# A change to a kernel

A Trainium2 kernel in Tile for eight cores. Each change is traced through the code before it is run; then its result is given, and at the end why.

## The inputs

From the reference program:

~~~python
D_MODEL = 1024
BATCH = 1
SEQ = 512
DEPTH = 2
MIX_WIDTH = D_MODEL
CONV_WIDTH = MIX_WIDTH // 2
ATT_WIDTH = MIX_WIDTH - CONV_WIDTH
HEAD_DIM = 64
N_ATT_HEADS = ATT_WIDTH // HEAD_DIM
N_CONV_GROUPS = CONV_WIDTH // HEAD_DIM
CONV_K = 3
N_MEM = 256
N_XHEADS = 4
XHEAD_DIM = D_MODEL // N_XHEADS
D_FF = 2816
Q_BLOCK = 128
EPS = 1e-6
IN_COLS = 3 * CONV_WIDTH + 3 * ATT_WIDTH + N_ATT_HEADS
SPLITS = [CONV_WIDTH, 2 * CONV_WIDTH, 3 * CONV_WIDTH,
          3 * CONV_WIDTH + ATT_WIDTH, 3 * CONV_WIDTH + 2 * ATT_WIDTH,
          3 * CONV_WIDTH + 3 * ATT_WIDTH]
kernel_name = "hybrid_conv_fox_macaron_memxattn"
_drawn_inputs = setup_float32
def setup_float32(seed: int = 0) -> dict:
    key = jax.random.key(0)
    ks = jax.random.split(key, 24)
    f32 = jnp.float32
    def w(k, shape, fan_in):
        return jax.random.normal(k, shape, f32) * (fan_in ** -0.5)
    def gain(k, shape):
        return 1.0 + 0.1 * jax.random.normal(k, shape, f32)
    return {
        "x": jax.random.normal(ks[0], (BATCH, SEQ, D_MODEL), f32),
        "mem": jax.random.normal(ks[1], (BATCH, N_MEM, D_MODEL), f32),
        "g_ffn1": gain(ks[2], (DEPTH, D_MODEL)),
        "w_ffn1_gu": w(ks[3], (DEPTH, D_MODEL, 2 * D_FF), D_MODEL),
        "w_ffn1_down": w(ks[4], (DEPTH, D_FF, D_MODEL), D_FF),
        "g_mix": gain(ks[5], (DEPTH, D_MODEL)),
        "w_mix_in": w(ks[6], (DEPTH, D_MODEL, IN_COLS), D_MODEL),
        "w_conv": w(ks[7], (DEPTH, CONV_K, CONV_WIDTH), CONV_K),
        "b_f": 2.0 + 0.5 * jax.random.normal(ks[8], (DEPTH, N_ATT_HEADS), f32),
        "g_conv_out": gain(ks[9], (DEPTH, CONV_WIDTH)),
        "g_att_out": gain(ks[10], (DEPTH, ATT_WIDTH)),
        "w_mix_out": w(ks[11], (DEPTH, MIX_WIDTH, D_MODEL), MIX_WIDTH),
        "g_xattn": gain(ks[12], (DEPTH, D_MODEL)),
        "g_mem": gain(ks[13], (DEPTH, D_MODEL)),
        "w_xq": w(ks[14], (DEPTH, D_MODEL, D_MODEL), D_MODEL),
        "w_xkv": w(ks[15], (DEPTH, D_MODEL, 2 * D_MODEL), D_MODEL),
        "w_xo": w(ks[16], (DEPTH, D_MODEL, D_MODEL), D_MODEL),
        "g_ffn2": gain(ks[17], (DEPTH, D_MODEL)),
        "w_ffn2_gu": w(ks[18], (DEPTH, D_MODEL, 2 * D_FF), D_MODEL),
        "w_ffn2_down": w(ks[19], (DEPTH, D_FF, D_MODEL), D_FF),
        "g_final": gain(ks[20], (D_MODEL,)),
    }
def setup_float32(seed=0):
    import zlib
    import numpy as np
    out = dict(_drawn_inputs(seed))
    spreads = {}
    factors = {'g_xattn': 5.229, 'g_mem': 3.328}
    for name, (base, spread) in spreads.items():
        noise = np.random.default_rng([zlib.crc32(name.encode()), seed]).standard_normal(out[name].shape)
        drawn = base * np.exp(spread * noise) if base else spread * noise
        out[name] = __import__('jax').numpy.asarray(drawn.astype(out[name].dtype))
    for name, factor in factors.items():
        out[name] = (out[name] * factor).astype(out[name].dtype)
    return out
def setup_inputs():
    return {k: jnp.asarray(v).astype(jnp.bfloat16) for k, v in setup_float32(0).items()}
~~~

## The kernel

This version passes the check below. Parts that the changes do not touch are left out, as marked.

~~~python
import concourse.bass as bass
import concourse.tile as tile
from concourse import mybir
ACT = mybir.ActivationFunctionType
ALU = mybir.AluOpType
AX = mybir.AxisListType
F32 = mybir.dt.float32
I32 = mybir.dt.int32
BF = mybir.dt.bfloat16
H16 = mybir.dt.float16
GROUP = [list(range(8))]
EPS = 1e-6
# ... lines 13 to 15 left out
def input_shard_spec():
    gain = (None, ALL8)
    return {
        "x": (None, None, ALL8),
        "mem": (None, None, ALL8),
        "g_ffn1": gain,
        "g_mem": gain,
# ... lines 23 to 32 left out
        "w_xq": (None, None, HEAD4),
        "w_xo": (None, None, ALL8),
    }
def kernel(tc, ins, outs):
    Kernel(tc, tc.nc, ins, outs[0]).build()
# ... lines 38 to 47 stand in the diff
            d.users.append((self, lat))
# ... lines 49 to 55 stand in the diff
        return t
    def issue(self):
        for t in reversed(self.tasks):
            t.tail = sum(d for _, d in t.steps) + max((lat + u.tail for u, lat in t.users), default=0.0)
        clock, todo = {}, list(self.tasks)
        waiting = {t.index: len(t.deps) for t in todo}
        ready = [t for t in todo if not t.deps]
        while ready:
            best = None
            for t in ready:
                if t.alloc and self.slots["att" if t.alloc == "acc" else t.alloc] < (3 if t.alloc == "acc" else 1):
                    continue
                at = max((d.end + lat for d, lat in t.deps), default=0.0)
                if t.steps:
                    at = max(at, clock.get(t.steps[0][0], 0.0))
                key = (round(at, 2), t.bulk, -t.tail - LEAD * (t.stream == 0))
                if best is None or key < best[0]:
                    best = key, t, at
# ... lines 74 to 79 stand in the diff
            if t.alloc:
                self.slots["att" if t.alloc == "acc" else t.alloc] -= 1
            if t.free:
                self.slots["att" if t.free == "acc" else t.free] += 1
            t.fn()
            ready.remove(t)
            for u, _ in t.users:
                waiting[u.index] -= 1
                if not waiting[u.index]:
                    ready.append(u)
class Kernel:
    def __init__(self, tc, nc, ins, out):
        self.tc, self.nc, self.ins, self.out = tc, nc, ins, out
    def build(self):
        tc, nc = self.tc, self.nc
        ET = mybir.EngineType
        with (
            tc.sbuf_pool(name="const", bufs=1) as self.cst,
            tc.sbuf_pool(name="wts", bufs=1) as self.wp,
            tc.sbuf_pool(name="xch", bufs=1) as self.xp,
# ... lines 100 to 107 stand in the diff
                tc.collective(replica_groups=GROUP, shared_outs=[t[:] for t in self.shared], sems=NSEM) as self.cc,
                tc.manual_schedule(engines={ET.PE, ET.Activation, ET.DVE, ET.Pool, ET.SP}),
            ):
                self.nsem = 0
                self.graph()
    def graph(self):
        self.plan = Plan({"mm": 3, "att": 5})
        self.task = self.plan.task
        self.loads_second()
        st = [self.start(s) for s in range(2)]
        for l in range(2):
            st = [self.ffn(s, l, 1, st[s], 4 + l) for s in range(2)]
# ... lines 120 to 128 stand in the diff
            self.finish(s, st[s])
        self.plan.issue()
    def mm(self):
        return self.pp.tile([128, 512], F32, name="mm", tag="mm", bufs=3)
    def acc(self):
        return self.pp.tile([128, 512], F32, name="acc", tag="att", bufs=5)
    def att(self):
        return self.pp.tile([128, 512], F32, name="att", tag="att", bufs=5)
    def buffers(self):
        self.shared = []
        def buf(shape, dtype, name):
            t = self.xp.tile(shape, dtype, name=name, tag=name, bufs=1)
            self.shared.append(t)
            return t
        self.xd = [buf([128, 8, 256], H16, f"xd{s}") for s in range(2)]
        self.hd = [buf([128, 22, 256], H16, f"hd{s}") for s in range(2)]
        self.yd = [[buf([128, 4, 256], H16, f"yd{s}{i}") for i in range(2)] for s in range(2)]
        self.od = [buf([128, 8, 2, 128], H16, f"od{s}") for s in range(2)]
        self.fd = [buf([128, 2, 8, 128], H16, f"fd{s}") for s in range(2)]
        self.md = [buf([128, 8, 256], H16, f"md{l}") for l in range(2)]
        self.ss = {(n, s): buf([128, 8, 2], F32, f"ss_{n}{s}") for n in "xca" for s in range(2)}
        self.ssm = buf([128, 8, 2], F32, "ss_m")
        w = self.wp
        self.gu = [w.tile([128, 2, 8, 352], BF, name=f"gu{b}") for b in range(2)]
        self.dn = [w.tile([128, 22, 128], BF, name=f"dn{b}") for b in range(2)]
        self.wi = w.tile([128, 8, 6, 64], BF, name="wi")
        self.wf = w.tile([128, 8, 1], BF, name="wf")
        self.wmo = w.tile([128, 2, 4, 128], BF, name="wmo")
        self.wq = w.tile([128, 8, 256], BF, name="wq")
        self.wxo = w.tile([128, 8, 128], BF, name="wxo")
        self.wkv = [w.tile([128, 2, 8, 256], BF, name=f"wkv{b}") for b in range(2)]
    def constants(self):
        nc, cst = self.nc, self.cst
        self.idf = cst.tile([128, 128], F32, name="idf")
# ... lines 163 to 177 left out
        self.one_h = cst.tile([128, 128], H16, name="one_h")
        nc.vector.memset(self.one_h[:], 1.0)
        self.g = cst.tile([128, 13], F32, name="g_f32")
        nc.vector.tensor_copy(self.g[:, 0:4], self.gbf[:, 0:4])
        maskf = cst.tile([128, 128], F32, name="maskf")
# ... lines 183 to 187 left out
        self.mask = cst.tile([128, 128], BF, name="mask")
        nc.gpsimd.tensor_copy(self.mask[:], maskf[:])
        self.upper = cst.tile([128, 128], F32, name="upper")
# ... lines 191 to 195 left out
        self.onesf = cst.tile([128, 128], F32, name="onesf")
        nc.gpsimd.memset(self.onesf[:], 1.0)
        self.qsc = cst.tile([128, 1], F32, name="qsc")
# ... lines 199 to 201 left out
        for l in range(2):
            t = cst.tile([128, 514], H16, name=f"ub{l}")
            nc.gpsimd.memset(t[:], 0.0)
            self.ub.append(t)
        self.sqy = {}
        for s in range(2):
            for n in ("c", "a"):
                t = self.cst.tile([128, 256], BF, name=f"sqy_{n}{s}")
                nc.gpsimd.memset(t[:], 0.0)
                self.sqy[n, s] = t
# ... lines 212 to 222 stand in the diff
        self.last_load, self.loads, self.W = None, [], {}
        self.load_ffn(0, 1, (), flight=9)
        self.ld_small = self.load_small()
# ... lines 226 to 233 stand in the diff
        self.wcb = cst.tile([64, 2, 3], BF, name="wc_bf")
        self.wc = cst.tile([64, 2, 3], F32, name="wc")
        self.gq = cst.tile([128, 13], F32, name="gq")
        self.taps = cst.tile([128, 2, 3, 128], BF, name="taps")
        nc.gpsimd.memset(self.taps[:], 0.0)
        self.bfb = cst.tile([128, 2], BF, name="bfr")
        self.bfr = cst.tile([128, 2], F32, name="bfr32")
        def fn():
            for i, n in enumerate(("g_mix", "g_xattn", "g_ffn2")):
                nc.sync.dma_start(out=g[:, 4 + 2 * i:6 + 2 * i], in_=ins[n].rearrange("l p -> p l"))
            nc.sync.dma_start(out=g[0:64, 10:12], in_=ins["g_conv_out"].rearrange("l p -> p l"))
            nc.sync.dma_start(out=g[64:128, 10:12], in_=ins["g_att_out"].rearrange("l p -> p l"))
            nc.sync.dma_start(out=g[:, 12:13], in_=ins["g_final"].rearrange("(p o) -> p o", o=1))
            for l in range(2):
                nc.sync.dma_start(out=self.wcb[:, l, :], in_=ins["w_conv"][l, :, :].rearrange("t p -> p t"))
                nc.sync.dma_start(out=self.bfb[:, l:l + 1], in_=ins["b_f"][l, bass.ds(self.pid, 1)].partition_broadcast(128))
        def conv():
            nc.vector.tensor_copy(self.g[:, 4:13], g[:, 4:13])
            nc.vector.tensor_scalar(self.gq[:], self.g[:], 0.25, None, op0=ALU.mult)
            nc.vector.tensor_copy(self.wc[:], self.wcb[:])
            nc.vector.tensor_copy(self.bfr[:], self.bfb[:])
        def taps():
            for l in range(2):
                for k in range(3):
                    nc.gpsimd.tensor_scalar(self.taps[0:64, l, k, 0:64], self.idb[0:64, 0:64], self.wc[:, l, k:k + 1], None, op0=ALU.mult)
# ... lines 259 to 265 stand in the diff
        box = []
        def fn():
            one = self.nc.sync.dma_start(out=out, in_=in_)
            box.append(one)
            if before is not None:
                self.tc.add_manual_dep(
                    one.ins, before[1][0].ins.name,
                    mybir.DependencyInfo(mybir.DependencyClass.Sync, mybir.DependencyReason.DATA), reason="pace",
                )
        t = self.task(fn, ("SP", 0.1), ("DMA", dma), deps=[*deps, self.last_load and (self.last_load, -9.0), before and before[0]], lat=1.9)
        self.loads.append((t, box))
        self.last_load = t
        return t
    def load_ffn(self, l, which, deps, flight=2):
        ins = self.ins
        gu_d, dn_d = ins[f"w_ffn{which}_gu"], ins[f"w_ffn{which}_down"]
        b = (2 * l + which - 1) % 2
        gu, dn = self.gu[b], self.dn[b]
        for i in range(2):
            for k2 in range(4):
                t = self.load(
                    gu[:, i, 2 * k2:2 * k2 + 2, :],
# ... lines 288 to 293 stand in the diff
            t = self.load(
                dn[:, 8 * j:8 * j + n, :].rearrange("p q c -> p (q c)"),
                rows[:, 128 * j:128 * j + w, :].rearrange("r (p q) c -> r p (q c)", p=16), 0.1 * n, deps, flight)
        self.W["dn", l, which] = dn, t
    def load_mix(self, l, deps):
        ins, pid = self.ins, self.pid
        w = ins["w_mix_in"]
        self.load(self.wf[:], w[l, :, bass.ds(pid + 3072, 1)].rearrange("(k p) c -> p k c", p=128), 0.45, deps)
        for slot, src in enumerate((1, 3, 2, 4, 0, 5)):
            t = self.load(self.wi[:, :, slot, :], w[l, :, bass.ds(pid * 64 + 512 * src, 64)].rearrange("(k p) c -> p k c", p=128), 0.73, deps)
        self.W["mix", l] = t
        for i in range(2):
            t = self.load(self.wmo[:, i, :, :], ins["w_mix_out"][l, 512 * i:512 * i + 512, :].rearrange("(p q) c -> p q c", q=4), 0.39, deps)
        self.W["mo", l] = t
    def load_x(self, l, deps):
        ins = self.ins
        for k in range(0, 8, 4):
            t = self.load(self.wq[:, k:k + 4, :], ins["w_xq"][l, 128 * k:128 * k + 512, :].rearrange("(k p) c -> p k c", p=128), 0.78, deps)
        self.W["xq", l] = t
        for k in range(0, 8, 4):
            t = self.load(self.wxo[:, k:k + 4, :], ins["w_xo"][l, 128 * k:128 * k + 512, :].rearrange("(k p) c -> p k c", p=128), 0.73, deps)
        self.W["xo", l] = t
    def load_kv(self, l, deps):
        ins = self.ins
        head = self.nc.s_assert_within((self.pid >> 1) * 256, 0, 768)
        for i in range(2):
            for k in range(0, 8, 2):
                t = self.load(
                    self.wkv[l][:, i, k:k + 2, :],
                    ins["w_xkv"][l, 128 * k:128 * k + 256, bass.ds(head + 1024 * i, 256)].rearrange("(k p) c -> p k c", p=128), 0.39, deps)
        self.W["kv", l] = t
    def memory_in(self, after):
        nc, task = self.nc, self.task
        st = self.mem = {}
        def tr():
            st["ps"] = ps = self.pp.tile([128, 256], BF, name="tp", tag="att", bufs=5)
            for i in range(2):
                nc.tensor.transpose(ps[:, 128 * i:128 * i + 128], self.mo[:, i, :], self.idb[:])
        def sq():
            st["sq"] = q = self.sb.tile([128, 256], BF, name="sq", tag="sqm", bufs=1)
            nc.scalar.activation(q[:], st["ps"][:], ACT.Square)
        def msg(l):
            st[l] = m = self.sb.tile([128, 256], H16, name="msg", tag="msgm", bufs=2)
            nc.vector.tensor_scalar(m[:], st["ps"][:], self.g[:, 2 + l:3 + l], None, op0=ALU.mult)
        t = task(tr, ("PE", 0.2), alloc="att")
        a = task(sq, ("ACT", 0.31), deps=[t])
        ms = [task(lambda l=l: msg(l), ("DVE", 0.34), deps=[t]) for l in range(2)]
        done = task(lambda: None, deps=[a, *ms], free="att", lat=0.0)
        arr = self.send_sumsq(lambda: st["sq"], self.mean, self.ssm, [done], after)
# ... lines 343 to 349 stand in the diff
        def kmm(d, k0):
            if k0 == 0:
                kv["ps", d] = self.mm()
            for k in range(k0, k0 + 4):
                nc.tensor.matmul(kv["ps", d][:, 0:256], wkv[:, 0, k, 128 * d:128 * d + 128], md[:, k, :], start=k == 0, stop=k == 7)
        def kev(d):
            if d == 0:
                kv["K"] = self.xp.tile([128, 2, 256], H16, name="K", tag="K", bufs=2)
            nc.vector.tensor_mul(kv["K"][:, d, :], kv["ps", d][:, 0:256], st["rowsm"][:])
        def vmm(m, k0):
            if k0 == 0:
                kv["ps", 2 + m] = self.mm()
            for k in range(k0, k0 + 4):
                nc.tensor.matmul(kv["ps", 2 + m][:, 0:256], md[:, k, 128 * m:128 * m + 128], wkv[:, 1, k, :], start=k == 0, stop=k == 7)
        def vev(m):
            if m == 0:
                kv["V"] = self.xp.tile([128, 2, 256], H16, name="V", tag="V", bufs=2)
            nc.scalar.activation(kv["V"][:, m, :], kv["ps", 2 + m][:, 0:256], ACT.Copy, scale=st["rm"][:, m:m + 1])
# ... lines 368 to 374 stand in the diff
    def send(self, args, dma, deps, repeat="R p f -> S p R f", **kw):
        def fn():
            dst, src = args()
            sem = self.cc.sems[self.nsem]
# ... lines 379 to 385 stand in the diff
            st["ps"] = ps = self.att()
            q = sq()
            for i in range(2):
                nc.tensor.matmul(ps[:, i:i + 1], q[:, 128 * i:128 * i + 128], lhs[:], start=True, stop=True)
        def ev():
            st["sm"] = sm = self.sb.tile([128, 2], F32, name="ssm", tag="ssm", bufs=6)
            nc.vector.tensor_scalar(sm[:], st["ps"][:, 0:2], EPS / 8, None, op0=ALU.add)
        t = self.task(mm, ("PE", 0.06), deps=deps, alloc="att")
        t = self.task(ev, ("DVE", 0.07), deps=[t], free="att")
        return self.send(lambda: (ss[:], st["sm"][:]), 0.02, [t, *after], "R p t -> S p R t")
    def rstd_rows(self, ss, st, key, deps, want_rows=True, want_r=True):
        nc, task = self.nc, self.task
# ... lines 398 to 407 left out
        def mm():
            st["psr" + key] = ps = self.att()
            for i in range(2):
                nc.tensor.matmul(ps[:, 128 * i:128 * i + 128], st["h" + key][:, i:i + 1].to_broadcast([128, 128]), self.idh[:], start=True, stop=True)
        def ev():
            st["rows" + key] = rows = self.sb.tile([128, 256], F32, name="rows" + key, tag="rows" + key, bufs=2 if key in "ac" else 1)
            nc.scalar.copy(rows[:], st["psr" + key][:, 0:256])
        t = task(red, ("DVE", 0.09), deps=deps)
        r = task(pw, ("POOL", 0.66), deps=[t])
        if not want_rows:
            return r, None
        t = task(half, ("DVE", 0.07), deps=[r]) if want_r else r
        t = task(mm, ("PE", 0.13), deps=[t], alloc="att")
        return r, task(ev, ("ACT", 0.26), deps=[t], free="att", lat=0.2)
    def scaled_x(self, s, st, key, gcol, t):
# ... lines 423 to 429 stand in the diff
        def sq():
            st["sq"] = q = self.sb.tile([128, 256], BF, name="sq", tag=f"sq{s}", bufs=2)
            nc.scalar.activation(q[:], st["x"][:], ACT.Square)
        xd = self.xd[s]
        a = self.send(lambda: (xd[:], st["msg"][:]), 1.46, [m])
# ... lines 435 to 441 left out
        return self.sb.tile([128, 256], F32, name="xr", tag=f"xr{s}", bufs=2)
    def start(self, s):
        STREAM[0] = s
        nc, task, st = self.nc, self.task, {}
        def tr():
            st["ps"] = ps = self.pp.tile([128, 256], BF, name="tp", tag="att", bufs=5)
            for i in range(2):
                nc.tensor.transpose(ps[:, 128 * i:128 * i + 128], self.xo[:, 2 * s + i, :], self.idb[:])
        def ev():
            st["x"] = self.new_x(s)
            nc.vector.tensor_copy(st["x"][:], st["ps"][:])
        def msg():
            nc.scalar.activation(self.new_msg(s, st)[:], st["ps"][:], ACT.Copy, scale=self.g[:, 0:1])
        t = task(tr, ("PE", 0.2), alloc="att")
        m = task(msg, ("ACT", 0.31), deps=[t])
        t = task(ev, ("DVE", 0.34), deps=[t])
        task(lambda: None, deps=[m, t], free="att", lat=0.0)
        if s:
            m = task(lambda: None, deps=[m, (self.W["gu", 0, 1][1], -1.0)], lat=0.0)
        return (st, *self.send_x(s, st, m, t))
    def ffn(self, s, l, which, state, gcol):
        STREAM[0] = s
        nc, task = self.nc, self.task
        st, arrived, summed = state
        gu, lgu = self.W["gu", l, which]
        dn, ldn = self.W["dn", l, which]
        xd, hd = self.xd[s], self.hd[s]
        _, rows = self.rstd_rows(self.ss["x", s], st, f"x{s}", [summed], want_r=False)
        def up(j, w, h, k0):
            if k0 == 0:
                st["ps", j, h] = self.mm()
            ps = st["ps", j, h]
# ... lines 474 to 483 stand in the diff
            nc.vector.tensor_mul(zu[:w], st["z", j][:w], st["ps", j, 1][:w, 0:256])
        def hidden(j, w):
            st["hid", j] = hid = self.sb.tile([128, 256], H16, name="hid", tag="hid", bufs=4)
            nc.vector.scalar_tensor_tensor(hid[:w], st["th", j][:w], 1.0, st["zu", j][:w], op0=ALU.add, op1=ALU.mult)
# ... lines 488 to 492 left out
        def scaled():
            st["dx"] = dx = self.sb.tile([128, 256], F32, name="dx", tag="dx", bufs=2)
            nc.vector.tensor_mul(dx[:], st["acc"][:, 0:256], st[f"rowsx{s}"][:])
        def residual():
# ... lines 497 to 512 stand in the diff
                "R (p q) f -> S (R p) q f", sizes={"p": 16}))
        t, self.hid_sent = None, arr[-1]
        for j in range(3):
            for i in range(8 * j, min(8 * j + 8, 22), 4):
                q = min(4, 22 - i)
                t = task(lambda i=i, q=q: down(i, q), ("PE", 0.131 * q), deps=[arr[j], ldn, t and (t, 0.0)], alloc="acc" if i == 0 else None, bulk=1)
        self.gu_done = [*self.gu_done, ups[-1]] if s else [ups[-1]]
        self.dn_done = [*self.dn_done, t] if s else [t]
        def message():
            nc.vector.scalar_tensor_tensor(self.new_msg(s, st)[:], st["dx"][:], g025, st["xg"][:], op0=ALU.mult, op1=ALU.add)
        t = sc = task(scaled, ("DVE", 0.34), deps=[t], free="acc")
        msg = None
        if gcol is not None:
            g025 = self.gq[:, gcol:gcol + 1]
            xg = self.scaled_x(s, st, "x", self.g[:, gcol:gcol + 1], st["xt"])
            msg = task(message, ("DVE", 0.4), deps=[t, xg])
        t = task(residual, ("DVE", 0.34), deps=[t, xg if gcol is not None else None])
        if s == 1:
            if (l, which) == (0, 1):
                self.load_ffn(1, 1, self.gu_done + self.dn_done)
            elif (l, which) == (0, 2):
                self.load_ffn(1, 2, self.gu_done + self.dn_done)
        if gcol is None:
            return st, sc, t
        return (st, *self.send_x(s, st, msg, t))
    def mix(self, l, states):
        nc = self.nc
        m = {}
        def shared():
            m["cn"] = self.sb.tile([128, 4], F32, name="cn", tag="cn", bufs=2)
            m["ka"] = self.sb.tile([128, 512], H16, name="ka", tag="ka", bufs=2)
            m["vt"] = self.sb.tile([128, 4, 128], H16, name="vt", tag="vt", bufs=2)
# ... lines 545 to 556 stand in the diff
        nc, task = self.nc, self.task
        st, arrived, summed = state
        wi, wf, wo = self.wi, self.wf, self.wmo
        lw, lo = self.W["mix", l], self.W["mo", l]
        xd, t0, ub = self.xd[s], 256 * s, self.ub[l]
        r, rows = self.rstd_rows(self.ss["x", s], st, f"x{s}", [summed])
        rk = f"rowsx{s}"
        def gates():
            st["psf"] = psf = self.att()
            for i in range(2):
                for k in range(8):
                    nc.tensor.matmul(psf[:, i:i + 1], xd[:, k, 128 * i:128 * i + 128], wf[:, k, :], start=k == 0, stop=k == 7)
        def small(n):
            return self.sb.tile([128, 2], F32, name=n, tag=f"{n}{s}", bufs=2)
        def g1():
            st["z"] = z = small("z")
            for i in range(2):
                nc.vector.tensor_scalar(z[:, i:i + 1], st["psf"][:, i:i + 1], st[f"rx{s}"][:, i:i + 1], self.bfr[:, l:l + 1], op0=ALU.mult, op1=ALU.add)
            st["az"] = az = small("az")
            nc.vector.scalar_tensor_tensor(az[:], z[:], -1.0, z[:], op0=ALU.mult, op1=ALU.max)
        def g2():
            st["t"] = t = small("t")
            nc.scalar.activation(t[:], st["az"][:], ACT.Exp, scale=-1.0)
        def g3():
            t, y = st["t"], small("ly")
            nc.vector.tensor_scalar(y[:], t[:], LN[3], LN[2], op0=ALU.mult, op1=ALU.add)
            nc.vector.tensor_mul(y[:], y[:], t[:])
            nc.vector.scalar_tensor_tensor(y[:], y[:], LN[1], t[:], op0=ALU.add, op1=ALU.mult)
            nc.vector.scalar_tensor_tensor(y[:], y[:], LN[0], t[:], op0=ALU.add, op1=ALU.mult)
            st["y"] = y
        def g4():
            st["ex"] = ex = small("lex")
            nc.scalar.activation(ex[:], st["y"][:], ACT.Exp, scale=-1.0)
        def g5():
            ex, t, z, y = st["ex"], st["t"], st["z"], st["y"]
            nc.vector.scalar_tensor_tensor(ex[:], t[:], 1.0, ex[:], op0=ALU.add, op1=ALU.mult)
            lf, pre = m["lf"], m["pre"]
            nc.vector.scalar_tensor_tensor(lf[:, 2 * s:2 * s + 2], ex[:], -1.0, st["zy"][:], op0=ALU.mult, op1=ALU.add)
# ... lines 595 to 602 left out
        def cum():
# ... lines 604 to 606 left out
                nc.tensor.matmul(psc[:, 0:2], self.upper[:], lf[:, 0:2], start=True, stop=False)
                nc.tensor.matmul(psc[:, 1:2], self.onesf[:], lf[:, 0:1], start=False, stop=True)
            else:
                nc.tensor.matmul(psc[:, 0:2], self.upper[:], lf[:, 2:4], start=True, stop=False)
                nc.tensor.matmul(psc[:, 0:2], self.onesf[:], m["pre"][:], start=False, stop=True)
# ... lines 612 to 624 stand in the diff
                st["ps1", h] = self.mm()
            for k in range(k0, k0 + 4):
                nc.tensor.matmul(st["ps1", h][:, 0:256], wi[:, k, 2 * h:2 * h + 2, :], xd[:, k, :], start=k == 0, stop=k == 7)
        def proj3(k0):
            if k0 == 0:
                st["ps3"] = self.mm()
            for k in range(k0, k0 + 4):
                nc.tensor.matmul(st["ps3"][:, 0:256], wi[:, k, 4:6, :], xd[:, k, :], start=k == 0, stop=k == 7)
        def rq_():
            st["rq"] = rq = self.sb.tile([128, 256], F32, name="rq", tag="rq", bufs=2)
            nc.scalar.activation(rq[:], st[rk][:], ACT.Copy, scale=self.qsc[:])
# ... lines 636 to 651 left out
        rq = task(rq_, ("ACT", 0.4), deps=[rows])
        p = task(lambda: proj1(0, 0), ("PE", 0.55), deps=[(f, 0.0)], alloc="mm")
        p = task(lambda: proj1(0, 4), ("PE", 0.55), deps=[(p, 0.0)])
        q = task(q_, ("DVE", 0.34), deps=[p, rq], free="mm")
        p = task(lambda: proj1(1, 0), ("PE", 0.55), deps=[(p, 0.0)], alloc="mm")
        p = task(lambda: proj1(1, 4), ("PE", 0.55), deps=[(p, 0.0)])
        k = task(k_, ("DVE", 0.34), deps=[p, rows, first], free="mm")
# ... lines 659 to 676 left out
        c = task(conv, ("PE", 0.4), deps=[u, self.ld_taps], alloc="att")
        c = task(conv_gate, ("DVE", 0.34), deps=[c, b], free="att")
# ... lines 679 to 696 left out
        def vexp(i):
            n = 128 * (2 * s + i + 1)
            st["e", i] = e = self.sb.tile([128, 512], H16, name="e", tag="e", bufs=3)
            st["sm", i] = sm = self.sb.tile([128, 1], F32, name="sm", tag="sm", bufs=4)
            nc.scalar.activation(e[:, 0:n], st["pss", i][:, 0:n], ACT.Exp, bias=st["nmx", i][:], accum_out=sm[:])
# ... lines 702 to 706 left out
                nc.tensor.matmul(st["pso"][:, 128 * i:128 * i + 128], m["vt"][:, j, :], st["pT", i][:, 128 * j:128 * j + 128], start=j == 0, stop=j == t)
        outs = []
        for i in range(2):
            n = 2 * s + i + 1
# ... lines 711 to 717 stand in the diff
            st["yma"] = ym = self.sb.tile([128, 256], H16, name="yma", tag="yma", bufs=2)
            nc.vector.tensor_scalar(ym[64:128, :], st["pso"][64:128, 0:256], self.g[64:128, 10 + l:11 + l], None, op0=ALU.mult)
        def att_sq():
            nc.scalar.activation(self.sqy["a", s][64:128, :], st["pso"][64:128, 0:256], ACT.Square)
        a1 = task(att_out, ("DVE", 0.4), deps=outs)
        a2 = task(att_sq, ("ACT", 0.31), deps=outs)
        task(lambda: None, deps=[a1, a2], free="acc", lat=0.0)
        ya = self.send(lambda: (self.yd[s][1][:], st["yma"][64:128, :]), 0.73, [a1], "R (p q) f -> S (R p) q f", sizes={"p": 16})
        ssa = self.send_sumsq(lambda: self.sqy["a", s], self.half, self.ss["a", s], [a2])
        _, rc = self.rstd_rows(self.ss["c", s], st, "c", [ssc], want_r=False)
        _, ra = self.rstd_rows(self.ss["a", s], st, "a", [ssa], want_r=False)
        def omm(i):
            st["psm", i] = self.mm()
# ... lines 731 to 736 left out
        def scaled():
# ... lines 738 to 744 left out
        def message():
            nc.vector.scalar_tensor_tensor(self.new_msg(s, st)[:], st["t2"][:], gcol, st["xg"][:], op0=ALU.mult, op1=ALU.add)
        o1 = task(lambda: omm(0), ("PE", 0.7), deps=[yc, lo], alloc="mm")
        o2 = task(lambda: omm(1), ("PE", 0.7), deps=[(o1, 0.0), ya], alloc="mm")
        t1 = task(part, ("DVE", 0.8), deps=[o1, rc], free="mm")
        xg = self.scaled_x(s, st, "t1", gcol, t1)
        t = task(scaled, ("DVE", 0.34), deps=[o2, ra, t1], free="mm")
# ... lines 752 to 755 left out
    def probs_T(self, st, i, blocks, t):
        nc, task = self.nc, self.task
# ... lines 758 to 762 left out
        def mm():
            st["psp", i] = psp = self.att()
            for j in range(blocks):
                nc.tensor.matmul(psp[:, 128 * j:128 * j + 128], st["e", i][:, 128 * j:128 * j + 128], st["dg", i][:], start=True, stop=True)
# ... lines 767 to 780 left out
    def xattn(self, s, l, state):
        STREAM[0] = s
        nc, task = self.nc, self.task
        st, arrived, summed = state
        wq, wo = self.wq, self.wxo
        kv, kvt = self.KV[l]
        xd, od = self.xd[s], self.od[s]
        par = (self.pid & 1) * 128
        r, _ = self.rstd_rows(self.ss["x", s], st, f"x{s}", [summed], want_rows=False)
# ... lines 790 to 808 left out
        def vexp():
            st["e", 0] = e = self.sb.tile([128, 512], H16, name="e", tag="e", bufs=3)
            st["sm", 0] = sm = self.sb.tile([128, 1], F32, name="sm", tag="sm", bufs=4)
            nc.scalar.activation(e[:, 0:256], st["pss", 0][:, 0:256], ACT.Exp, bias=st["nmx", 0][:], scale=st["ro"][:], accum_out=sm[:])
# ... lines 813 to 834 left out
        t = task(score, ("PE", 0.26), deps=[t, kvt], alloc="att")
        t = task(vmax, ("DVE", 0.55), deps=[t, ro])
        t = task(vexp, ("ACT", 0.36), deps=[t], free="att", lat=0.25)
        t = self.probs_T(st, 0, 2, t)
        t = task(pv, ("PE", 0.26), deps=[t], alloc="att")
        t = task(oev, ("ACT", 0.26), deps=[t], free="att")
        t = self.send(lambda: (od[:], st["om"][:]), 1.46, [t], "R p d t -> S p R d t")
        t = ot = task(omm, ("PE", 1.05), deps=[t, self.W["xo", l]], alloc="acc")
# ... lines 843 to 846 left out
        def message():
            nc.vector.scalar_tensor_tensor(self.new_msg(s, st)[:], st["acc"][:, 0:256], gcol, st["xg"][:], op0=ALU.mult, op1=ALU.add)
        xg = self.scaled_x(s, st, "x", gcol, st["xt"])
        msg = task(message, ("DVE", 0.34), deps=[t, xg])
        t = task(residual, ("DVE", 0.34), deps=[t, (msg, 0.0)], free="acc")
        return (st, *self.send_x(s, st, msg, t))
    def finish(self, s, state):
        STREAM[0] = s
        nc, task = self.nc, self.task
        st, dx, t = state
        xg = self.scaled_x(s, st, "x", self.g[:, 12:13], st["xt"])
        def scaled():
            st["y"] = y = self.sb.tile([128, 256], H16, name="y", tag="y", bufs=2)
            nc.vector.scalar_tensor_tensor(y[:], st["dx"][:], self.gq[:, 12:13], st["xg"][:], op0=ALU.mult, op1=ALU.add)
        def sq():
            st["sq"] = q = self.sb.tile([128, 256], BF, name="sq", tag=f"sq{s}", bufs=2)
            nc.scalar.activation(q[:], st["x"][:], ACT.Square)
        def tr():
            st["ps"] = ps = self.pp.tile([128, 2, 128], H16, name="tp", tag="att", bufs=5)
            for i in range(2):
                nc.tensor.transpose(ps[:, i, :], st["y"][:, 128 * i:128 * i + 128], self.idh[:])
# ... lines 868 to 874 stand in the diff
        fd = self.fd[s]
        b = self.send_sumsq(lambda: st["sq"], self.mean, self.ss["x", s], [b])
        a = self.send(lambda: (fd[:], st["ym"][:]), 1.46, [a], "R p t f -> S p t R f")
        r, _ = self.rstd_rows(self.ss["x", s], st, f"x{s}", [b], want_rows=False)
        def out(i):
# ... lines 880 to 892 stand in the diff
~~~

## The check

Each version is built for the chip and then run in the instruction-level simulator with its race detector on. The run must end, and the outputs must be finite and agree with the reference within bounds. A version can fail by a data race, a semaphore race, a deadlock, NaN or inf, wrong values, a read of memory that it has not written, or a refusal by the build. The simulator fills memory that was never written with NaN and refuses most reads of bytes that still belong to an earlier tile. Tile gives a tile its slot at its first write; tiles of one tag take their slots in the order in which the code first writes them, while other ready work may be reordered; a deadlock over slots is found when the kernel is built. The race detector takes semaphore waits and drains, with what follows from them, as order. Queue order serves between TensorE's matmuls and transposes, except in the row-tile case below; on another engine it does not order a compute instruction's write after an earlier compute instruction's read, whatever the distance. It also counts as data races, when nothing orders them, two engines on one PSUM bank and 32-partition quadrant, reads included; two matmuls from different row tiles of one tiling mode into one bank and quadrant; and two Pool instructions in which different Q7 cores both read or both write the same 16 partitions, the cores being counted from each operand's start partition. A wait on an engine's compute instruction covers its earlier compute instructions. Most reads of SBUF or PSUM bytes last written under another tensor's name are refused, padding included.

## Change 1, to the kernel above

~~~diff
--- before.py
+++ after.py
@@ -38,10 +38,12 @@
 STREAM = [0]
 LN = (0.997449, -0.471301, 0.225686, -0.058757)
 LEAD = 10
+LAT = {"PE": 0.2, "DVE": 0.14, "ACT": 0.17}
 class Task:
     def __init__(self, fn, steps, deps, alloc, free, lat, index):
         self.fn, self.steps, self.alloc, self.free, self.lat, self.index = fn, steps, alloc, free, lat, index
-        deps = [d if isinstance(d, tuple) else (d, d.lat) for d in deps if d is not None]
+        own = steps[0][0] if steps else None
+        deps = [d if isinstance(d, tuple) else (d, 0.02 if d.steps and own == d.steps[-1][0] != "DMA" else d.lat) for d in deps if d is not None]
         self.deps = deps
         self.users, self.tail, self.end = [], 0.0, None
         for d, lat in deps:
@@ -49,7 +51,9 @@
 class Plan:
     def __init__(self, slots):
         self.slots, self.tasks = dict(slots), []
-    def task(self, fn, *steps, deps=(), alloc=None, free=None, lat=0.13, bulk=0):
+    def task(self, fn, *steps, deps=(), alloc=None, free=None, lat=None, bulk=0):
+        if lat is None:
+            lat = LAT.get(steps[-1][0], 0.14) if steps else 0.0
         t = Task(fn, steps, deps, alloc, free, lat, len(self.tasks))
         t.stream, t.bulk = STREAM[0], bulk
         self.tasks.append(t)
@@ -74,6 +78,9 @@
             assert best is not None, "no task can run"
             _, t, at = best
             for engine, d in t.steps:
+                if engine is None:
+                    at += d
+                    continue
                 at = max(at, clock.get(engine, 0.0)) + d
                 clock[engine] = at
             t.end = at
@@ -100,8 +107,8 @@
             tc.sbuf_pool(name="work", bufs=2) as self.sb,
             tc.psum_pool(name="ps", bufs=1) as self.pp,
         ):
+            self.buffers()
             self.pid = nc.partition_id()
-            self.buffers()
             self.loads_first()
             self.constants()
             with (
@@ -120,9 +127,10 @@
             if l == 0:
                 self.memory_in([(self.hid_sent, -1.0)])
             if l == 0:
-                self.kv(0)
-                self.kv(1)
+                self.kv(0, None)
             st = self.mix(l, st)
+            if l:
+                self.kv(1, self.mix_first)
             st = [self.xattn(s, l, st[s]) for s in range(2)]
             st = [self.ffn(s, l, 2, st[s], 1 if l == 0 else None) for s in range(2)]
         for s in range(2):
@@ -212,11 +220,11 @@
     def loads_first(self):
         nc, ins, cst = self.nc, self.ins, self.cst
         self.xo = self.sb.tile([128, 4, 128], BF, name="xo", tag="xo", bufs=1)
+        self.gbf = g = cst.tile([128, 13], BF, name="g_bf")
+        gains = lambda i, n: nc.scalar.dma_start(out=g[:, 2 * i:2 * i + 2], in_=ins[n].rearrange("l p -> p l"))
         for s in range(2):
-            nc.sync.dma_start(out=self.xo[:, 2 * s:2 * s + 2, :], in_=ins["x"][0, 256 * s:256 * s + 256, :].rearrange("(i p) c -> p i c", p=128))
-        self.gbf = g = cst.tile([128, 13], BF, name="g_bf")
-        for i, n in enumerate(("g_ffn1", "g_mem")):
-            nc.scalar.dma_start(out=g[:, 2 * i:2 * i + 2], in_=ins[n].rearrange("l p -> p l"))
+            nc.scalar.dma_start(out=self.xo[:, 2 * s:2 * s + 2, :], in_=ins["x"][0, 256 * s:256 * s + 256, :].rearrange("(i p) c -> p i c", p=128))
+            gains(s, ("g_ffn1", "g_mem")[s])
         self.mo = self.sb.tile([128, 2, 128], BF, name="mo", tag="mo", bufs=1)
         nc.scalar.dma_start(out=self.mo[:], in_=ins["mem"][0, :, :].rearrange("(i p) c -> p i c", p=128))
     def loads_second(self):
@@ -226,8 +234,8 @@
         self.load_mix(0, ())
         self.load_kv(0, ())
         self.load_x(0, ())
+        self.load_ffn(0, 2, ())
         self.load_kv(1, ())
-        self.load_ffn(0, 2, ())
     def load_small(self):
         nc, ins, cst = self.nc, self.ins, self.cst
         g = self.gbf
@@ -259,7 +267,7 @@
         t = self.task(fn, ("SP", 5.0), deps=[(self.last_load, -9.0)], lat=2.5)
         self.last_load = t
         t = self.task(conv, ("DVE", 0.4), deps=[t])
-        self.ld_taps = self.task(taps, ("POOL", 1.2), deps=[t])
+        self.ld_taps = self.task(taps, ("POOL", 2.5), deps=[t])
         return t
     def load(self, out, in_, dma, deps=(), flight=2):
         before = self.loads[-flight] if len(self.loads) >= flight else None
@@ -288,6 +296,8 @@
                     gu_d[l, 256 * k2:256 * k2 + 256, bass.ds(self.pid * 352 + 2816 * i, 352)].rearrange("(k p) c -> p k c", p=128),
                     0.54, deps, flight)
         self.W["gu", l, which] = gu, t
+        if (l, which) == (0, 1):
+            self.W["first"] = [t for t, _ in self.loads]
         rows = dn_d[l, :, :].rearrange("(r x) c -> r x c", r=8)
         for j in range(3):
             w, n = (128, 8) if j < 2 else (96, 6)
@@ -343,7 +353,7 @@
         self.md_in = [self.send(lambda l=l: (self.md[l][:], st[l][:]), 1.46, [ms[l], arr]) for l in range(2)]
         self.mem_r, self.mem_rows = self.rstd_rows(self.ssm, st, "m", [arr])
         self.KV = {}
-    def kv(self, l):
+    def kv(self, l, after):
         nc, task, st = self.nc, self.task, self.mem
         wkv, md = self.wkv[l], self.md[l]
         kv = {}
@@ -368,7 +378,7 @@
         ev, b = [], None
         for fn, fe, eng, r in ((kmm, kev, "DVE", self.mem_rows), (vmm, vev, "ACT", self.mem_r)):
             for d in range(2):
-                a = task(lambda fn=fn, d=d: fn(d, 0), ("PE", 0.525), deps=[self.md_in[l], self.W["kv", l], r, b and (b, 0.0)], alloc="mm", bulk=1)
+                a = task(lambda fn=fn, d=d: fn(d, 0), ("PE", 0.525), deps=[self.md_in[l], self.W["kv", l], r, after, b and (b, 0.0)], alloc="mm", bulk=1)
                 b = task(lambda fn=fn, d=d: fn(d, 4), ("PE", 0.525), deps=[(a, 0.0)], bulk=1)
                 ev.append(task(lambda fe=fe, d=d: fe(d), (eng, 0.34), deps=[b, *ev[-1:]], free="mm"))
         self.KV[l] = kv, task(lambda: None, deps=ev, lat=0.0)
@@ -379,7 +389,7 @@
             self.nsem += 1
             inc = self.cc.remote_dma_broadcast_einops(dst, src, remote_sem=sem, repeat=repeat, **kw)
             self.cc.wait_inc(sem, inc, acquire=[dst])
-        return self.task(fn, ("POOL", 0.06), ("DMA", dma), deps=deps, lat=1.45)
+        return self.task(fn, ("POOL", 0.03), (None, 0.37), ("DMA", dma), deps=deps, lat=0.35)
     def send_sumsq(self, sq, lhs, ss, deps, after=()):
         nc, st = self.nc, {}
         def mm():
@@ -423,7 +433,7 @@
         def fn():
             st["xg"] = m = self.sb.tile([128, 256], F32, name="xg", tag=f"xg{s}", bufs=1)
             self.nc.scalar.activation(m[:], st[key][:], ACT.Copy, scale=gcol)
-        return self.task(fn, ("ACT", 0.31), deps=[t, self.ld_small])
+        return self.task(fn, ("ACT", 0.4), deps=[t, self.ld_small])
     def send_x(self, s, st, m, t):
         nc, task = self.nc, self.task
         st["xt"] = t
@@ -474,10 +484,10 @@
             for k in range(k0, k0 + 4):
                 nc.tensor.matmul(ps[:w, 0:256], gu[:, h, k, 128 * j:128 * j + w], xd[:, k, :], start=k == 0, stop=k == 7)
         def gate(j, w):
-            st["z", j] = z = self.sb.tile([128, 256], F32, name="gz", tag="gz", bufs=3)
+            st["z", j] = z = self.sb.tile([128, 256], F32, name="gz", tag="gz", bufs=5)
             nc.vector.tensor_mul(z[:w], st["ps", j, 0][:w, 0:256], st[f"rowsx{s}"][:w])
         def tanh(j, w):
-            st["th", j] = th = self.sb.tile([128, 256], F32, name="th", tag="th", bufs=3)
+            st["th", j] = th = self.sb.tile([128, 256], F32, name="th", tag="th", bufs=4)
             nc.scalar.activation(th[:w], st["z", j][:w], ACT.Tanh, scale=0.5)
         def gated(j, w):
             st["zu", j] = zu = self.sb.tile([128, 256], F32, name="zu", tag="zu", bufs=3)
@@ -497,16 +507,32 @@
             xr = self.new_x(s)
             nc.vector.scalar_tensor_tensor(xr[:], st["dx"][:], 0.25, st["x"][:], op0=ALU.mult, op1=ALU.add)
             st["x"] = xr
-        ups, arr = [], []
+        ups, arr, done = [], [], {}
+        early = (s, l, which) == (0, 0, 1)
+        if early:
+            def first_up(j, w, h, k2):
+                if k2 == 0:
+                    st["ps", j, h] = self.att() if h else self.mm()
+                for k in (2 * k2, 2 * k2 + 1):
+                    nc.tensor.matmul(st["ps", j, h][:w, 0:256], gu[:, h, k, 128 * j:128 * j + w], xd[:, k, :], start=k == 0, stop=k == 7)
+            t = None
+            for h in range(2):
+                for k2 in range(4):
+                    for j in range(3):
+                        t = done[j, h] = task(
+                            lambda j=j, h=h, k2=k2: first_up(j, 128 if j < 2 else 96, h, k2), ("PE", 0.3),
+                            deps=[arrived, self.W["first"][4 * h + k2], t], alloc=None if k2 else ("att" if h else "mm"))
+            ups = [t]
         for j in range(3):
             w, q = (128, 8) if j < 2 else (96, 6)
-            for h in range(2):
+            for h in range(2) if not early else ():
                 for k0 in (0, 4):
                     t = task(lambda j=j, w=w, h=h, k0=k0: up(j, w, h, k0), ("PE", 0.525), deps=[arrived, lgu, *((u, 0.0) for u in ups[-1:])], alloc=None if k0 else "mm", bulk=1)
                     ups.append(t)
-            t = task(lambda j=j, w=w: gate(j, w), ("DVE", 0.34), deps=[ups[-3], rows], free="mm")
+                done[j, h] = t
+            t = task(lambda j=j, w=w: gate(j, w), ("DVE", 0.34), deps=[done[j, 0], rows], free="mm")
             th = task(lambda j=j, w=w: tanh(j, w), ("ACT", 0.31), deps=[t])
-            t = task(lambda j=j, w=w: gated(j, w), ("DVE", 0.34), deps=[t, ups[-1]], free="mm")
+            t = task(lambda j=j, w=w: gated(j, w), ("DVE", 0.34), deps=[t, done[j, 1]], free="att" if early else "mm")
             t = task(lambda j=j, w=w: hidden(j, w), ("DVE", 0.34), deps=[t, th])
             arr.append(self.send(
                 lambda j=j, w=w, q=q: (hd[:, 8 * j:8 * j + q, :], st["hid", j][:w]), 0.182 * q, [t],
@@ -545,12 +571,13 @@
             m["lf"] = self.sb.tile([128, 4], F32, name="lf", tag="lf", bufs=2)
             m["pre"] = self.sb.tile([128, 2], F32, name="pre", tag="pre", bufs=2)
         first = self.task(shared)
-        out, self.mix_done, before = [], [], {}
+        out, self.mix_done, before, self.gates = [], [], {}, []
         for s in range(2):
             state, before = self.mix_stream(s, l, states[s], m, before, first)
             out.append(state)
         if l == 0:
             self.load_mix(1, self.mix_done)
+        self.mix_first = self.gates[0]
         return out
     def mix_stream(self, s, l, state, m, other, first):
         STREAM[0] = s
@@ -612,13 +639,14 @@
         def neg():
             nc.vector.tensor_scalar(m["cn"][:, 2 * s:2 * s + 2], st["psc"][:, 0:2], -1.0, None, op0=ALU.mult)
         f = task(gates, ("PE", 0.45), deps=[arrived, lw], alloc="att")
-        c = task(g1, ("DVE", 0.45), deps=[f, r, self.ld_small], free="att")
+        self.gates.append(f)
+        c = task(g1, ("DVE", 0.57), deps=[f, r, self.ld_small], free="att")
         c = task(g2, ("ACT", 0.1), deps=[c], lat=0.2)
         c = task(g3, ("DVE", 0.67), deps=[c])
         e = task(g4, ("ACT", 0.1), deps=[c], lat=0.2)
         c = task(g6, ("DVE", 0.27), deps=[c])
         c = lft = task(g5, ("DVE", 0.47), deps=[c, e, first, other.get("lf")])
-        c = task(cum, ("PE", 0.3), deps=[c], alloc="att", lat=0.2)
+        c = task(cum, ("PE", 0.39), deps=[c], alloc="att")
         cn = task(neg, ("DVE", 0.1), deps=[c, first], free="att")
         def proj1(h, k0):
             if k0 == 0:
@@ -711,7 +739,7 @@
             t = task(lambda i=i: score(i), ("PE", 0.08 * n + 0.3 + s), deps=[q, k, other.get("k"), other.get("c")], alloc="att")
             t = task(lambda i=i: decay(i, 2 * s, 2 * s + i + 1), ("PE", 0.25 * i + 0.25), deps=[(t, 0.0), cn])
             t = task(lambda i=i: vmax(i), ("DVE", 0.07 + 0.13 * n), deps=[t])
-            t = task(lambda i=i: vexp(i), ("ACT", 0.26 + 0.1 * n), deps=[t], free="att", lat=0.15)
+            t = task(lambda i=i: vexp(i), ("ACT", 0.35 + 0.08 * n), deps=[t], free="att")
             t = self.probs_T(st, i, n, t)
             outs.append(task(lambda i=i: pv(i), ("PE", 0.06 * n), deps=[t, v, *outs, other.get("v")], alloc="acc" if i == 0 else None))
         def att_out():
@@ -868,7 +896,7 @@
         def ev():
             st["ym"] = ym = self.sb.tile([128, 2, 128], H16, name="yo", tag="yo", bufs=2)
             nc.scalar.copy(ym[:], st["ps"][:])
-        a = task(scaled, ("DVE", 0.4), deps=[dx, xg])
+        a = task(scaled, ("DVE", 0.4), deps=[dx, xg, t])
         b = task(sq, ("ACT", 0.31), deps=[t])
         a = task(tr, ("PE", 0.22), deps=[a], alloc="att")
         a = task(ev, ("ACT", 0.26), deps=[a], free="att")
@@ -880,13 +908,10 @@
             if "o" not in st:
                 st["o"] = self.sb.tile([128, 2, 8, 128], BF, name="o", tag="o", bufs=1)
             o, rr = st["o"], st[f"rx{s}"]
-            if i:
-                nc.scalar.activation(o[:, i, :, :], fd[:, i, :, :], ACT.Copy, scale=rr[:, i:i + 1])
-            else:
-                nc.vector.tensor_scalar(o[:, i, :, :], fd[:, i, :, :], rr[:, i:i + 1], None, op0=ALU.mult)
+            nc.vector.tensor_scalar(o[:, i, :, :], fd[:, i, :, :], rr[:, i:i + 1], None, op0=ALU.mult)
         def store(i):
             nc.sync.dma_start(out=self.out[0, 256 * s + 128 * i:256 * s + 128 * i + 128, :], in_=st["o"][:, i, :, :].rearrange("p r f -> p (r f)"))
         for i in range(2):
-            t = task(lambda i=i: out(i), (("DVE", "ACT")[i], 0.7), deps=[a, r])
+            t = task(lambda i=i: out(i), ("DVE", 0.4), deps=[a, r])
             task(lambda i=i: store(i), ("SP", 0.6), deps=[t])
 NSEM = 2 * (2 + 2 * 17 + 4) + 3
~~~

### Trace

1. Hunks in order.
- `LAT`, `own`, `lat=None`, `engine is None`: planner timing, which changes the order in which `t.fn()` emits code.
- `buffers()` moves before `partition_id()`.
- `kv(1)` moves to layer 1, after `mix`; tags `K`, `V` (bufs=2), `mm`.
- The `xo` loads move from SP to the ACT queue, interleaved with the gains.
- `load_ffn(0,2)` and `load_kv(1)` swap places.
- `W["first"]` is new; `kv` gains an `after` dependency.
- `send` gets new planner steps; several durations change.
- `gz` bufs go 3→5, `th` 3→4.
- `early` path: six open PSUM groups for (s,l,which)=(0,0,1).
- `self.gates` and `mix_first` are new.
- `finish`: `scaled` gains dep `t`; `out(1)` moves from ACT to DVE.

2. Planner code. The condition `own == d.steps[-1][0] != "DMA"` only selects a latency. Tuple deps pass through unchanged. In `send`, `(None, 0.37)` is the middle step, so `steps[0][0]` is "POOL" and `steps[-1][0]` is "DMA". `sum(d for _, d in t.steps)` still works. With `lat=0.35` given, `LAT` is not consulted. No Python error arises.

3. `W["first"]`. `loads_second` sets `self.loads = []`, then calls `load_ffn(0, 1, (), flight=9)`. The loop over i (2) and k2 (4) appends 8 loads before the `dn` loads, so entry 4i+k2 writes `gu[:, i, 2k2:2k2+2, :]`. `first_up` reads `gu[:, h, k, ...]` for k in (2k2, 2k2+1) and depends on `W["first"][4*h+k2]`.
- h=0, k2=0: entry 0, rows 0,1.
- h=1, k2=1: entry 5, rows 2,3.
- h=1, k2=3: entry 7, rows 6,7.

Each read has its writer emitted earlier, so Tile records the RAW edge. For j=2 the columns are 256:352 with w=96, inside the 352.

4. Accumulation in `first_up`. `start=k==0` fires at k2=0 and `stop=k==7` at k2=3. Can one group's `start` clear another's bits? The Trainium skill (PSUM — Partial Sum Buffer) states that a first matmul clears the bits of the whole bank on its quadrants, and warns against two open groups in one bank. Each (j,h) has its own [128,512] F32 tile, a full 2 KiB bank, on distinct slots. Interleaving by j therefore touches only separate banks. All matmuls contract over 128 partitions, so no row tiles are involved. `done[j,h]` is overwritten per k2 and ends as the k2=3 task, which is what `gate` and `gated` wait on.

5. Planner slot counts, from mm 3 and att 5. For h=0, k2=0 the j=0,1,2 tasks take mm down to 0. `gate(j)` frees one mm each and depends on `done[j,0]` and `rows`. `rows` needs att slots (`send_sumsq` mm, `rstd_rows` mm), and h=1 takes three att. Could the early path starve `rows`?
- It holds at most 3 of the 5 att slots until `gated`.
- The other early holders are `tr` (freed after msg/ev), the sumsq mm and the rstd mm. Each is freed by an evacuation that needs no slot.
- So two slots keep cycling and `rows` completes.
- An `acc` alloc needs 3 free. Stream 0's `down` follows its own `gated` tasks.
- Stream 1's `up` needs mm, which is free only after stream 0's `gate`, and its `down` waits until att frees. Those frees do not depend on stream 1.

Balance: 3 mm are taken and 3 freed by `gate`; 3 att are taken and 3 freed by `gated` (`"att" if early`). The assert "no task can run" is not reached here. Since emission follows these counts, each PSUM slot's last reader is emitted before its next first write.

6. SBUF tags without planner accounting. Can a tile's first write be emitted before the reader that releases its slot, on the same engine? In the early path all three `gate` tasks can be emitted before any `gated`, giving three live `gz`. Stream 1's `gate(j)` may add more: it runs ahead of its own `gated(j)`, and `gate(j+1)` needs `done[j+1,0]`. That can give five live, which is the new bufs=5. A sixth needs stream 1's third `gate` while stream 0's `gated(0)` is still unemitted. But stream 0's h=1 tasks are bulk=0 with `LEAD`, so they win ties against the bulk=1 `up` tasks. For `th`, three from stream 0 plus one fit in 4. A fifth `tanh` would wait on ACT for `hidden` on DVE, whose inputs come from earlier `tanh` calls and PE. This closes only by estimated order, so a risk remains.

7. Retimed order for other tags (`zu` 3, `hid` 4, `e` 3, `ssm` 6). `zu` is released by `hidden` of the same j, which becomes ready 0.02 after `gated` once `tanh` is done. The exact planner order cannot be run by hand. Nothing printed forces an overflow.

8. Semaphores. `self.cc.sems[self.nsem]` is taken fresh per `send`. The number of sends is unchanged, because `kv` sends nothing and the early path still makes three per ffn. `NSEM` = 2·40+3 = 83 stays valid. All cores run the same plan, so the indices match.

9. Shared buffers across cores. Could a faster send overwrite `xd`, `hd` or `ss` while a peer still reads? The dataflow dependencies are unchanged: the next `xd[s]` send follows `down`, which needs `hd` from every peer, and each peer produces `hd` after its `up` reads. In the early path `hidden(j)` follows `done[j,1]`, but j=0's send precedes later PE reads only for j=1,2. `down` waits on all `arr[j]`, which closes it. How Tile orders remote writes lies in omitted builder code.

10. `kv(1)` late.
- `self.mix(1)` sets `mix_first` to layer 1's stream-0 `gates` task, before `kv(1, ...)` runs. `KV[1]` is set before `xattn(s,1)` reads it.
- `md[1]` and `wkv[1]` have dedicated buffers.
- `rowsm` has tag bufs=1 and a single tile, and `K`/`V` have two tiles on bufs=2.
- The tag of `st["rm"]` is in omitted lines 398–407.
- `kv` frees mm after `kev`/`vev`, whose deps (`r`, earlier `ev`) are already available.

11. Load order. `gu[1]`/`dn[1]` for (0,2) are first writes with no earlier reader. `load_kv(1)` now follows them, and its consumer is later still. The pacing deps form a chain with no cycle.

12. ACT-queue loads. The Trainium skill (DMA: Bandwidth & Descriptors) lists ACT as an HWDGE issuer for plain copies, and the dtypes are bf16 on both sides. `gains(0)` writes g[:,0:2] and `gains(1)` writes g[:,2:4], covering the 0:4 read in `constants`.

13. `finish`. `out` runs on DVE with an H16 input, an F32 pointer scalar and a BF output, all SBUF at partition 0, which is legal. Tag `o` has bufs=1: stream 1's first write waits for stream 0's SP stores. If stream 1's `out(0)` were emitted between stream 0's two `out` tasks on DVE, it would deadlock. Stream 0's pair share deps and have `LEAD` priority, so they are emitted consecutively, ahead of the lagging stream. Dep `t` moves `scaled` after `residual`, and `xg` still comes from `st["xt"]`, as before.

14. Space. The growth is 2 KiB for `gz` and 1 KiB for `th` per partition. PSUM stays at 3+5 banks.

15. Weighing. No certain fault was found. The riskiest access is the six interleaved accumulation groups reading partly loaded `gu`, closed by `W["first"][4 * h + k2]` and by `free="att" if early`. The residual risk is a slot deadlock from the new order. A pass is expected.

Verdict before the run: it passes the check (chance of passing: 80 in 100).

### Result

The version passed the check.

## Why change 1 passed

A near version deadlocked:

~~~text
concourse.bass_interp.DeadlockException: Deadlock detected!
Tile gz_401 (needed by I-402, InstTensorTensor from kernel.py::488) is waiting for a slot of tag 'gz' (without tag= or offset=, a tile's tag is its name) of pool 'work' (bufs=3); all of that tag's slots are held by gz_362, gz_369, gz_385.
Tile mm_446 (needed by I-447, InstMatmult from kernel.py::485) is waiting for a slot of tag 'mm' (without tag= or offset=, a tile's tag is its name) of pool 'ps' (bufs=3); all of that tag's slots are held by mm_364, mm_403, mm_425.
If the tiles on a line above must be live at the same time, raise bufs= for their tag or give some of them another tag.
[cut]
~~~

From that version to this one:

~~~diff
--- before.py
+++ after.py
@@ -485,8 +485,8 @@
                 nc.tensor.matmul(ps[:w, 0:256], gu[:, h, k, 128 * j:128 * j + w], xd[:, k, :], start=k == 0, stop=k == 7)
         def gate(j, w):
-            st["z", j] = z = self.sb.tile([128, 256], F32, name="gz", tag="gz", bufs=3)
+            st["z", j] = z = self.sb.tile([128, 256], F32, name="gz", tag="gz", bufs=5)
             nc.vector.tensor_mul(z[:w], st["ps", j, 0][:w, 0:256], st[f"rowsx{s}"][:w])
         def tanh(j, w):
-            st["th", j] = th = self.sb.tile([128, 256], F32, name="th", tag="th", bufs=3)
+            st["th", j] = th = self.sb.tile([128, 256], F32, name="th", tag="th", bufs=4)
             nc.scalar.activation(th[:w], st["z", j][:w], ACT.Tanh, scale=0.5)
         def gated(j, w):
~~~

The riskiest place is the `early` path together with the `gz` tag, which `Plan({"mm": 3, "att": 5})` does not count. All `h=0` groups of `first_up` are issued before any `h=1` group. So the three `gate` tasks can each write a `gz` tile before any `gated` runs, since `gated` needs `done[j, 1]`. Each `gate` frees an `mm` slot, stream 1's `up` takes it, and stream 1's `gate` then wants a fourth `gz`.

The rule comes from the message: tiles of one tag that must be live together need that many `bufs`. With `bufs=3`, `gz_401` waited on `gz_362`, `gz_369`, `gz_385`, and `mm_446` on `mm_364`, `mm_403`, `mm_425`. The message does not name the cycle. Likely the fourth `gate` stood on DVE ahead of the `gated` that releases the oldest `gz`, which left its `mm` bank held and TensorE stalled.

In the earlier kernel the ordinary loop put `h=0` and `h=1` of one j next to each other, so `gated(j)` likely followed `gate(j)` closely and three slots sufficed. `tag="gz", bufs=5` closes the fault for this issue order. The two lines changed together, so `th` at `bufs=4` being needed is not run separately.

The other risk is closed by separate banks for the six groups and by `self.W["first"][4 * h + k2]`.

On a chip. No chip run of this version is shown, and a pass in the simulator leaves that open.

The trace in hindsight. No step that decided the verdict is shown false, but two details are wrong. Steps 1 and 15 speak of six open or interleaved groups, while the chain on `t` ends the three `h=0` groups before any `h=1` group starts, so the early path has only three open at a time. Step 10 lists `r` among the deps of `kev`/`vev`, while it is a dep of the first matmul task and reaches them only through `b`. Step 6 decided it: three live `gz` from the early path plus stream 1's `gate`; the near run stopped at a fourth `gz` tile, whose stream the message does not name. Its bound of five rested on an estimated planner order, as did steps 7 and 13; the pass settles those slot doubts for this build. Steps 9 and 10 rested on left-out code (remote ordering, the tag of `st["rm"]`), and step 14 formed no space total. Step 8's 83 recounts: 2·(2+34+4)+3.

To carry over. When a change lets several producer tasks run ahead of their consumers in a hand-ordered schedule, count the tiles live at once for every tag the planner does not track, across both streams, against its `bufs`.
